# A change to a kernel

A Trainium2 kernel in Tile for eight cores. Each change is traced through the code before it is run; then its result is given, and at the end why.

## The inputs

From the reference program:

~~~python
D_MODEL = 2048
BATCH = 1
SEQ = 512
DEPTH = 1
MIX_WIDTH = D_MODEL
HG_DK = 128
HG_DV = 128
HG_HEADS = (MIX_WIDTH // 2) // HG_DV
HG_K = HG_HEADS * HG_DK
HG_V = HG_HEADS * HG_DV
GDN_DK = 128
GDN_DV = 128
GDN_HEADS = (MIX_WIDTH - HG_V) // GDN_DV
GDN_K = GDN_HEADS * GDN_DK
GDN_V = GDN_HEADS * GDN_DV
CONV_W = 4
CHUNK = 64
D_FF = 4 * D_MODEL
N_DIR = 2
EPS = 1e-6
IN_SPLITS = (HG_K, HG_K, HG_K, HG_V, HG_V,
             GDN_K, GDN_K, GDN_V, GDN_V,
             N_DIR * GDN_HEADS, N_DIR * GDN_HEADS)
IN_COLS = sum(IN_SPLITS)
kernel_name = "hymba_style_hgrn2_gated_deltanet_encoder_layer"
_first_inputs = setup_float32
_narrow_inputs = setup_float32
~~~

The reference program's inputs, by name, type and shape, before any split over the cores:

~~~text
x: bfloat16 [1, 512, 2048]
norm1_w: bfloat16 [1, 2048]
w_in: bfloat16 [1, 2048, 9248]
hg_lb_logits_fwd: bfloat16 [2, 1024]
hg_lb_logits_bwd: bfloat16 [2, 1024]
hg_norm_w: bfloat16 [1, 128]
gdn_conv_w: bfloat16 [1, 4, 3072]
gdn_a_log: bfloat16 [1, 2, 8]
gdn_dt_bias: bfloat16 [1, 2, 8]
gdn_norm_w: bfloat16 [1, 128]
w_out: bfloat16 [1, 2048, 2048]
norm2_w: bfloat16 [1, 2048]
w_mlp_in: bfloat16 [1, 2048, 8192]
w_mlp_out: bfloat16 [1, 8192, 2048]
final_norm_w: bfloat16 [2048]
~~~

## The kernel

This version passes the check below. Parts that the changes do not touch are left out, as marked.

~~~python
from contextlib import ExitStack
import numpy as np
import ml_dtypes
import concourse.bass as bass
import concourse.tile as tile
from concourse import mybir
ALL8 = ("core_a", "core_b", "hbm")
GROUPS = [list(range(8))]
BF = mybir.dt.bfloat16
F32 = mybir.dt.float32
U8 = mybir.dt.uint8
ACT = mybir.ActivationFunctionType
ALU = mybir.AluOpType
P, T, D, KT = 128, 512, 2048, 16
EPS = 1e-6
S_HQ, S_HFF, S_HFB, S_HI, S_HG, S_GQ, S_GK, S_GV, S_GZ = range(9)
def input_shard_spec():
    return {
        "hg_lb_logits_fwd": (None, ALL8),
        "hg_lb_logits_bwd": (None, ALL8),
        "gdn_a_log": (None, None, ALL8),
        "gdn_dt_bias": (None, None, ALL8),
# ... lines 23 to 28 left out
    }
def _const_bf():
    i = np.arange(P)
    ident = np.eye(P)
    s, t = i[:, None], i[None, :]
    neg_f = np.where(s <= t, 0.0, -1e9)
    neg_b = np.where(s >= t, 0.0, -1e9)
    tf, tb = s <= t, s >= t
    return np.concatenate([ident, neg_f, neg_b, tf, tb, ~tf, ~tb], 1).astype(ml_dtypes.bfloat16)
def _const_u8():
    r = np.arange(P)
    parts = []
# ... lines 41 to 52 left out
def kernel(tc, ins, outs):
    nc = tc.nc
    out = outs[0]
    V, S, G, PE = nc.vector, nc.scalar, nc.gpsimd, nc.tensor
# ... lines 57 to 61 left out
    with ExitStack() as top:
        wp = top.enter_context(tc.sbuf_pool(name="wp", bufs=1))
        cp = top.enter_context(tc.sbuf_pool(name="cp", bufs=1))
# ... lines 65 to 67 left out
        cq = ph1.enter_context(tc.sbuf_pool(name="cq", bufs=1))
        xst = ExitStack()
        xp = xst.enter_context(tc.sbuf_pool(name="xp", bufs=1))
        NB = {"s": 3, "h": 2, "a": 1}
        def psg(name, shape=(P, 512), dt=F32, tag="s"):
            return pp.tile(list(shape), dt, name=name, tag=tag, bufs=NB[tag])
        def psm(name, shape=(P, 512), dt=F32):
            return pp.tile(list(shape), dt, name=name, tag="mm", bufs=2)
        x = ins["x"]
        rows = cq.tile([64, P], BF, name="rows")
        cbf = cp.tile([P, cbf_np.shape[1]], BF, name="cbf")
        S.dma_start(out=cbf[:, 0:128], in_=cbf_d[:, 0:128])
        S.dma_start(out=rows[0:8, :], in_=ins["norm1_w"][0, :].rearrange("(a b) -> a b", b=P))
        S.preload_act_table_set("natural_log_exp_and_others")
        xq = xp.tile([P, 2, 1024], BF, name="xq")
# ... lines 83 to 85 left out
        ident = cbf[:, 0:128]
        neg = [cbf[:, 128:256], cbf[:, 256:384]]
        w_in = ins["w_in"]
        wst = {}
        EV = KT * 256 + 32
        pair = {}
        def load_stream(si):
            n_ = len(wst)
            if n_ % 2 == 0:
                pair[0] = winp.tile([P, EV], BF, name=f"wpair{n_ // 2}", tag=f"pair{n_ // 2}")
            t_ = pair[0][:, (n_ % 2) * 2048:(n_ % 2) * 2048 + 2048].rearrange("p (k c) -> p k c", c=P)
            nc.sync.dma_start(out=t_, in_=w_in[0, :, bass.ds(pid * P + si * 1024, P)].rearrange("(k p) c -> p k c", p=P))
            wst[si] = t_
        load_stream(S_GK)
        whi = winp.tile([P, KT, P], BF, name="whi", tag="whi")
        wba = winp.tile([P, KT, 32], BF, name="wba", tag="wba")
        scal = cq.tile([P, 4], BF, name="scal")
        nc.sync.dma_start(out=cbf[:, 128:], in_=cbf_d[:, 128:])
        rows2 = cq.tile([32, P], BF, name="rows2")
# ... lines 105 to 109 left out
        cu = cq.tile([P, cu_np.shape[1]], U8, name="cu")
        nc.sync.dma_start(out=cu[:], in_=cu_d[:, :])
        G.dma_start(out=rows2[12:14, :], in_=ins["norm2_w"][0, :].rearrange("(a b) -> a b", b=P))
        G.dma_start(out=rows2[14:15, :], in_=ins["hg_norm_w"][:, :])
        G.dma_start(out=rows2[15:16, :], in_=ins["gdn_norm_w"][:, :])
        G.dma_start(out=rows2[16:18, :], in_=ins["hg_lb_logits_fwd"][:, :])
        G.dma_start(out=rows2[18:20, :], in_=ins["hg_lb_logits_bwd"][:, :])
        tri = [cbf[:, 384:512], cbf[:, 512:640]]
        ntri = [cbf[:, 640:768], cbf[:, 768:896]]
        epsc = cp.tile([P, 2], F32, name="epsc")
        G.memset(epsc[:, 0:1], EPS)
        G.memset(epsc[:, 1:2], 128 * EPS)
        ones1 = cq.tile([P, P], BF, name="ones1")
        G.memset(ones1[:], 1.0)
        ones128 = cq.tile([P, P], BF, name="ones128")
        G.memset(ones128[:], 128.0)
        onesm = cp.tile([P, P], BF, name="onesm")
        G.memset(onesm[:], 1.0 / 128)
        zer = cq.tile([P, P], BF, name="zer")
        G.memset(zer[:], 0.0)
        rsF = cq.tile([P, T], BF, name="rsF")
        G.memset(rsF[:], 1.0)
        G.memset(rsF[:].rearrange("p (n c) -> p n c", c=128)[:, :, 0:1], 0.0)
        rsB = cq.tile([P, T], BF, name="rsB")
        G.memset(rsB[:], 1.0)
        G.memset(rsB[:].rearrange("p (n c) -> p n c", c=128)[:, :, 127:128], 0.0)
        rps = psg("rps", (P, 64), BF, "a")
        PE.transpose(rps[:, 0:8], rows[0:8, :], ident[0:8, 0:8])
        n1T = cq.tile([P, 8], F32, name="n1T")
        V.tensor_copy(n1T[:], rps[:, 0:8])
        def zero_bank(ap_):
            PE.matmul(ap_, zer[:], zer[:].unsqueeze(1).broadcast_to([P, 4, P]), start=True, stop=False, skip_group_check=True)
        hts = [winp.tile([P, 4, 2, 4, P], BF, name=f"ht{a}", tag=f"ht{a}") for a in range(2)]
        KA = [f * 8 + a * 4 + j for a in range(2) for j in range(4) for f in range(2)]
        KO = KA[::-1]
        def hk(kt):
            return hts[(kt % 8) // 4][:, :, kt // 8, kt % 4, :]
        ss1 = cp.tile([P, 4], F32, name="ss1")
        rstd1 = cp.tile([P, 1], F32, name="rstd1")
        junk = xp.tile([P, 1024], BF, name="junk")
        junk2 = xp.tile([P, 1024], BF, name="junk2")
        vhg = winp.tile([P, 4, P], BF, name="vhg")
        bg = winp.tile([P, 4, 4], F32, name="bg")
        hs = [xp.tile([P, 4, P], BF, name=f"hs{a}") for a in range(2)]
        bgp = psg("bgp", (P, 4, 32), tag="h")
        def bg_mm(a):
            for tt in range(4):
                for kt in KA[8 * a:8 * a + 8]:
                    PE.matmul(bgp[:, tt, :], hk(kt)[:, tt, :], wba[:, kt, :], start=a + tt == 0 and kt == KA[0], stop=kt == KA[-1], skip_group_check=True)
        ET_ = mybir.EngineType
        with tc.collective(replica_groups=GROUPS, shared_outs=[hts[0][:], hts[1][:]], sems=2) as cc, \
# ... lines 161 to 170 left out
            for a in range(2):
# ... lines 172 to 175 left out
                inc = cc.remote_dma_broadcast_einops(hts[a][:].rearrange("p t f j c -> p (t f) j c"), hs[a][:], remote_sem=cc.sems[a], repeat="R p j c -> S p R j c")
                cc.wait_inc(cc.sems[a], inc, acquire=[hts[a][:]])
            wps = psg("warm", tag="h")
            for i in range(10):
# ... lines 180 to 182 left out
            if True:
# ... lines 184 to 189 left out
                xown = cp.tile([P, 4, 256], BF, name="xown")
# ... lines 191 to 193 left out
                wo = wp.tile([P, KT, 256], BF, name="wo")
                nc.sync.dma_start(out=wo[:], in_=ins["w_out"][0].rearrange("(k p) c -> p k c", p=P))
                w1 = wp.tile([P, KT, 1024], BF, name="w1", tag="w1")
                for h in range(4):
                    nc.sync.dma_start(out=w1[:, 4 * h:4 * h + 4, :], in_=ins["w_mlp_in"][0, 512 * h:512 * h + 512, :].rearrange("(k p) c -> p k c", p=P))
                fnw = cp.tile([P, 256], BF, name="fnw")
                nc.sync.dma_start(out=fnw[:], in_=ins["final_norm_w"][0:256].partition_broadcast(P))
        xst.close()
        sp = ph1.enter_context(tc.sbuf_pool(name="sp", bufs=1, reuse_waits="tile"))
        rp2 = psg("rp2", (P, 64), BF, "a")
        PE.transpose(rp2[:, 0:20], rows2[0:20, :], ident[0:20, 0:20])
        cols = cp.tile([P, 20], F32, name="cols")
        V.tensor_copy(cols[:], rp2[:, 0:20])
        n2T = cols[:, 12:14]
        hgn, gdnn = cols[:, 14:15], cols[:, 15:16]
        CL = -40.0
        def tmp(name, tag, bufs):
            return sp.tile([P, T], F32, name=name, tag=tag, bufs=bufs)
        def proj(si, name, tag, bufs):
            ps = psm(name)
            for kt in KO:
                PE.matmul(ps[:], wst[si][:, kt, :], hk(kt), start=kt == KO[0], stop=kt == KO[-1])
            u = tmp(name + "_u", tag, bufs)
            with tc.high_priority(2000):
                V.tensor_scalar(u[:], ps[:], CL, None, op0=ALU.max)
            return u
        dg = cq.tile([P, 12, P], BF, name="dg")
        for i in (4, 5, 6, 7, 0, 1, 2, 3, 8, 9, 10, 11):
            V.tensor_scalar(dg[:, i, :], ident, cols[:, i:i + 1], None, op0=ALU.mult)
        def stream(si, name):
            ps = psm(name)
            ko = KA if si == S_GK else KO
            for kt in ko:
                PE.matmul(ps[:], wst[si][:, kt, :], hk(kt), start=kt == ko[0], stop=kt == ko[-1])
            u = sp.tile([P, T + 3], BF, name=name + "_pad", tag="upad", bufs=2)
            G.memset(u[:, 0:2], 0.0)
            G.memset(u[:, T + 2:T + 3], 0.0)
            with tc.high_priority(2000):
                S.copy(u[:, 2:T + 2], ps[:])
            return u
        def conv(u, name, cidx):
            pc = psg(name + "_c", tag="a")
            for j in range(4):
                PE.matmul(pc[:], dg[:, cidx * 4 + j, :], u[:, j:j + T], start=j == 0, stop=j == 3)
            return pc
        def conv_stream(si, name, cidx, outdt, pc=None):
# ... lines 240 to 243 left out
            o = uc if outdt == F32 else sp.tile([P, T], outdt, name=name + "_s")
# ... lines 245 to 251 left out
        def l2n(oe, name, ones, eps):
            o, rn = oe
            sq = sp.tile([P, T], BF, name=name + "_sq", tag="sq", bufs=2)
            S.activation(sq[:], o[:], ACT.Square)
            pn = psg(name + "_n", tag="a")
            PE.matmul(pn[:], ones[:], sq[:], start=True, stop=True)
            S.activation(rn[:], pn[:], ACT.Ln, bias=eps)
            S.activation(rn[:], rn[:], ACT.Exp, scale=-0.5)
            r = sp.tile([P, T], BF, name=name + "_nb")
            V.tensor_tensor(out=r[:], in0=o[:], in1=rn[:], op=ALU.mult)
            return r
        gk_u = sp.tile([P, T + 3], BF, name="gk_pad", tag="upad", bufs=2)
# ... lines 264 to 267 left out
        with tc.manual_schedule(engines={ET_.PE, ET_.Activation, ET_.DVE}):
# ... lines 269 to 281 left out
        kn_sq = sp.tile([P, T], BF, name="kn_sq", tag="sq", bufs=2)
        kn = sp.tile([P, T], BF, name="kn_nb")
# ... lines 284 to 297 left out
        beta = sp.tile([P, 4, 2], F32, name="beta")
# ... lines 299 to 302 left out
        nbeta = sp.tile([P, 4, 2], F32, name="nbeta")
        V.tensor_scalar(nbeta[:], beta[:], -1.0, None, op0=ALU.mult)
        za = sp.tile([P, 4, 2], F32, name="za")
        V.tensor_tensor(out=za[:], in0=bg[:, :, 2:4], in1=scal[:, 2:4].unsqueeze(1).broadcast_to([P, 4, 2]), op=ALU.add)
        ab = sp.tile([P, 4, 2], F32, name="ab")
        V.scalar_tensor_tensor(out=ab[:], in0=za[:], scalar=-1.0, in1=za[:], op0=ALU.mult, op1=ALU.max)
        S.activation(ab[:], ab[:], ACT.Exp, scale=-1.0)
        S.activation(ab[:], ab[:], ACT.Ln, bias=1.0)
        sfp = sp.tile([P, 4, 2], F32, name="sfp")
        V.scalar_tensor_tensor(out=sfp[:], in0=za[:], scalar=0.0, in1=ab[:], op0=ALU.max, op1=ALU.add)
        ea = sp.tile([P, 2], F32, name="ea")
        S.activation(ea[:], scal[:, 0:2], ACT.Exp)
        g = sp.tile([P, 2, 4], F32, name="g")
        V.scalar_tensor_tensor(out=g[:].rearrange("p d c -> p c d"), in0=sfp[:], scalar=-1.0,
                               in1=ea[:].unsqueeze(1).broadcast_to([P, 4, 2]), op0=ALU.mult, op1=ALU.mult)
        g3 = sp.tile([P, 3, 8], BF, name="g3")
        gr = sp.tile([P, 2, 8], F32, name="gr")
        gv = g[:].rearrange("p d c -> p (d c)")
        V.tensor_copy(g3[:, 0, :], gv)
        V.tensor_tensor(out=gr[:, 0, :], in0=gv, in1=g3[:, 0, :], op=ALU.subtract)
        V.tensor_copy(g3[:, 1, :], gr[:, 0, :])
        V.tensor_tensor(out=gr[:, 1, :], in0=gr[:, 0, :], in1=g3[:, 1, :], op=ALU.subtract)
        V.tensor_copy(g3[:, 2, :], gr[:, 1, :])
        pcg = psg("pcg", (P, 2, 3, 4))
        for d in range(2):
            for i_, lh in enumerate((tri[d], ntri[d], ones1[:])):
                for k_ in range(3):
                    PE.matmul(pcg[:, d, i_, :], lh, g3[:, k_, d * 4:d * 4 + 4], start=k_ == 0, stop=k_ == 2)
        ngc = sp.tile([P, 2, 4], F32, name="ngc")
        V.tensor_scalar(ngc[:], pcg[:, :, 0, :], -1.0, None, op0=ALU.mult)
        ec = sp.tile([P, 2, 3, 4], F32, name="ec")
        S.activation(ec[:], pcg[:], ACT.Exp)
        egB, ET = [], []
        for d in range(2):
            pb = psg(f"gcB{d}", (P, 4, P))
            for c in range(4):
                for k_ in range(3):
                    PE.matmul(pb[:, c, :], g3[:, k_, d * 4 + c:d * 4 + c + 1].broadcast_to([P, P]), tri[d], start=c + k_ == 0, stop=False, skip_group_check=True)
            e_ = sp.tile([P, T], BF, name=f"egB{d}")
            S.activation(e_[:], pb[:].rearrange("p c t -> p (c t)"), ACT.Exp)
            egB.append(e_)
            for c in range(4):
                PE.matmul(pb[:, c, :], ident, neg[d], start=False, stop=True, skip_group_check=True)
            et = sp.tile([P, 4, P], BF, name=f"ET{d}")
            for c in range(4):
                S.activation(et[:, c, :], pb[:, c, :], ACT.Exp, bias=ngc[:, d, c:c + 1])
            ET.append(et)
        xn2T = cp.tile([P, 2, 4, P], BF, name="xn2T")
        idf2 = cp.tile([P, P], F32, name="idf2")
        G.tensor_copy(idf2[:], ident)
        pG = psg("pG", (P, 4, P))
        for c in range(4):
            PE.matmul(pG[:, c, :], kn[:, c * P:(c + 1) * P], kn[:, c * P:(c + 1) * P], start=True, stop=True)
        nat = []
        for d in range(2):
            n_ = sp.tile([P, 4, P], BF, name=f"nat{d}")
# ... lines 359 to 364 left out
        kT = sp.tile([P, 4, P], BF, name="kT")
        S.copy(kT[:], pk[:])
        kd, kst = [], []
        for d in range(2):
            a_ = sp.tile([P, 4, P], BF, name=f"kd{d}")
            G.tensor_tensor(out=a_[:], in0=kT[:], in1=ec[:, d, 0, :].unsqueeze(2).broadcast_to([P, 4, P]), op=ALU.mult)
            b_ = sp.tile([P, 4, P], BF, name=f"kst{d}")
# ... lines 372 to 374 left out
        X, Z, Y = [], [], []
        with tc.issue_after(x_sent):
            for d in range(2):
                x_ = sp.tile([P, 4, P], BF, name=f"X{d}")
                z_ = sp.tile([P, 4, P], BF, name=f"Z{d}")
                y_ = sp.tile([P, 4, P], BF, name=f"Y{d}")
# ... lines 381 to 385 left out
                Y.append(y_)
        def colsel(t_, l, par):
            sz = 1 << l
            return t_[:].rearrange("p c (j b s) -> p (c j) b s", b=2, s=sz)[:, :, par, :]
        def lmask(l, kind):
            m = cu[:, (l * 2 + kind) * 64:(l * 2 + kind) * 64 + 64]
            return m
        def mview(ap_, l):
            return ap_.rearrange("p c (j s) -> p (c j) s", s=1 << l)
        cum = cq.tile([P, 14, 4, 64], U8, name="cum")
        with tc.issue_after(x_sent):
            G.tensor_copy(cum[:], cu[:, 0:896].rearrange("p (a b) -> p a b", b=64).unsqueeze(2).broadcast_to([P, 14, 4, 64]))
        def halfc(t_, l, par):
            return t_.rearrange("p (j b s) -> p j b s", b=2, s=1 << l)[:, :, par, :]
        for d in range(2):
# ... lines 401 to 430 left out
        dl = sp.tile([P, 2], F32, name="dl")
        V.tensor_tensor(out=dl[:], in0=cols[:, 16:20:2], in1=cols[:, 17:20:2], op=ALU.subtract)
        V.tensor_scalar(dl[:], dl[:], CL, None, op0=ALU.max)
        lbt = sp.tile([P, 2], F32, name="lbt")
        S.activation(lbt[:], dl[:], ACT.Exp, scale=-1.0)
        S.activation(lbt[:], lbt[:], ACT.Ln, bias=1.0)
        nlk = sp.tile([P, 2], F32, name="nlk")
        V.scalar_tensor_tensor(out=nlk[:], in0=dl[:], scalar=-1.0, in1=lbt[:], op0=ALU.mult, op1=ALU.subtract)
        S.activation(lbt[:], lbt[:], ACT.Exp, scale=-1.0)
        qx, kx, alph, Sref, aT = [], [], [], [], []
        scale_q = 128.0 ** -0.5
        hb_, hm_, hd_ = [], [], []
        for d, si in ((0, S_HFF), (1, S_HFB)):
# ... lines 444 to 463 left out
        vt = sp.tile([P, 4, P], BF, name="vt")
# ... lines 465 to 471 left out
        for d in range(2):
            qk_ = sp.tile([P, 4, P], BF, name=f"qkT{d}")
            V.tensor_tensor(out=qk_[:], in0=pQ[:], in1=ET[d][:], op=ALU.mult)
            qkT.append(qk_)
            qe_ = sp.tile([P, T], BF, name=f"qe{d}")
# ... lines 477 to 479 left out
        for d in range(2):
# ... lines 481 to 483 left out
            n_ = sp.tile([P, 4, P], BF, name=f"nw{d}")
# ... lines 485 to 490 left out
        vn = [sp.tile([P, 4, P], BF, name=f"vn{d}") for d in range(2)]
# ... lines 492 to 499 left out
        for step in range(4):
            for d in range(2):
# ... lines 502 to 505 left out
                nmm = 2 if step > 0 else 1
                def omm(lh, rh):
                    cnt_o[c] += 1
                    PE.matmul(po[:, c, :], lh, rh, start=step + d == 0, stop=cnt_o[c] == (4 if c in (1, 2) else 3), skip_group_check=True)
                if step > 0:
                    omm(Sb[d][:], qe[d][:, c * P:(c + 1) * P])
                if step < 3:
                    pkv = psg(f"pkv{step}{d}", (P, P), tag="a")
                    PE.matmul(pkv[:], kst[d][:, c, :], vn[d][:, c, :], start=True, stop=True)
                    sb_ = sp.tile([P, P], BF, name=f"S{step}{d}", tag=f"S{d}", bufs=2)
# ... lines 516 to 522 left out
        for tt in range(4):
# ... lines 524 to 527 left out
        KB = [[(1, 0, 1), (2, 0, 2), (3, 0, 3)], [(2, 3, 4), (1, 2, 4), (0, 0, 4)]]
        for d in range(2):
# ... lines 530 to 539 left out
            fx = sp.tile([P, 68], F32, name=f"fx{d}")
# ... lines 541 to 550 left out
            k_ = sp.tile([P, T], BF, name=f"kx{d}")
            S.activation(k_[:], m_[:], ACT.Exp, scale=-1.0, bias=nlk[:, d:d + 1])
            k4 = k_[:].rearrange("p (n c) -> p n c", c=32)
            ks_ = sp.tile([P, T], BF, name=f"ksx{d}", tag="ksx", bufs=1)
            G.tensor_tensor(out=ks_[:].rearrange("p (n c) -> p n c", c=32), in0=k4, in1=fx[:, 16:32].unsqueeze(2).broadcast_to([P, 16, 32]), op=ALU.mult)
            ko = {}
            for i, j0, j1 in KB[d]:
                ko[i] = sp.tile([P, 4, (j1 - j0) * 32], BF, name=f"ko{d}{i}")
# ... lines 559 to 566 left out
            kt_ = sp.tile([P, 4, P], BF, name=f"kxT{d}")
# ... lines 568 to 572 left out
            sr = sp.tile([P, 4, P], BF, name=f"Sref{d}")
            kv0, kv1, kv2 = [kvp[:, n, :] for n in rng]
            _, n1, n2 = rng
            st = 1 if d == 0 else -1
            S.copy(sr[:, n1, :], kv0)
            u_ = sp.tile([P, P], F32, name=f"U{d}")
            V.tensor_copy(u_[:], kv0)
            V.scalar_tensor_tensor(out=u_[:], in0=u_[:], scalar=fx[:, 32 + n1:33 + n1], in1=kv1, op0=ALU.mult, op1=ALU.add)
            G.tensor_copy(sr[:, n2, :], u_[:])
            V.scalar_tensor_tensor(out=sr[:, n2 + st, :], in0=u_[:], scalar=fx[:, 32 + n2:33 + n2], in1=kv2, op0=ALU.mult, op1=ALU.add)
            Sref.append(sr)
        uq = proj(S_HQ, "hq", "th", 8)
        Lq = tmp("Lq", "th", 8)
        S.activation(Lq[:], uq[:], ACT.Exp, scale=-1.0)
        S.activation(Lq[:], Lq[:], ACT.Ln, bias=1.0)
        pxo = psg("pxo", (P, 2, 4, P), BF, "a")
        for j in range(2):
            for tt in range(4):
                PE.transpose(pxo[:, j, tt, :], xown[:, tt, j * P:(j + 1) * P], ident)
            S.activation(xn2T[:, j], pxo[:, j], ACT.Copy, scale=n2T[:, j:j + 1])
        for d in range(2):
            df, fx, k_, ko = hd_[d], fxs[d], kxs[d], kos[d]
            V.tensor_tensor(out=df[:], in0=df[:], in1=Lq[:], op=ALU.subtract)
            S.activation(df[:], df[:], ACT.Exp)
            q_ = sp.tile([P, T], BF, name=f"qx{d}")
            V.scalar_tensor_tensor(out=q_[:], in0=uq[:], scalar=scale_q, in1=df[:], op0=ALU.mult, op1=ALU.mult)
            q4 = q_[:].rearrange("p (n c) -> p n c", c=32)
            qi = sp.tile([P, T], BF, name=f"qi{d}")
            G.tensor_tensor(out=qi[:].rearrange("p (n c) -> p n c", c=32), in0=q4, in1=fx[:, 0:16].unsqueeze(2).broadcast_to([P, 16, 32]), op=ALU.mult)
            qx.append(qi)
            pa = psg(f"pa{d}", (P, 4, P), tag="h")
            zero_bank(pa[:])
            for n in range(16):
                if d == 1 and n % 4 == 0:
                    continue
                o_ = (n % 4) * 32
                PE.matmul(pa[o_:o_ + 32, n // 4, o_:o_ + 32], k_[:, n * 32:n * 32 + 32], q_[:, n * 32:n * 32 + 32], start=False, stop=True, skip_group_check=True, tile_position=(0, o_))
            for i, j0, j1 in KB[d]:
                for c in range(4):
                    PE.matmul(pa[j0 * 32:j1 * 32, c, i * 32:i * 32 + 32], ko[i][:, c, :], q_[:, c * 128 + i * 32:c * 128 + i * 32 + 32], start=False, stop=True,
                              skip_group_check=True, tile_position=(0, j0 * 32))
            a_ = sp.tile([P, 4, P], BF, name=f"aT{d}")
            with tc.issue_after(x_sent):
                G.memset(a_[:], 0.0)
            V.copy_predicated(a_[:], cu[:, 896 + d * 128:1024 + d * 128].unsqueeze(1).broadcast_to([P, 4, P]), pa[:])
            aT.append(a_)
        poh = psg("po_hg", tag="h")
        zero_bank(poh[:].rearrange("p (c t) -> p c t", c=4))
        for p4 in range(4):
            PE.matmul(poh[:, p4 * P:(p4 + 1) * P], vhg[:, p4, :], aT[0][:, p4, :], start=False, stop=False, skip_group_check=True)
            PE.matmul(poh[:, p4 * P:(p4 + 1) * P], vhg[:, p4, :], aT[1][:, p4, :], start=False, stop=False, skip_group_check=True)
        for n in range(4):
            sl = slice(n * P, n * P + P)
            if n > 0:
                PE.matmul(poh[:, sl], Sref[0][:, n, :], qx[0][:, sl], start=False, stop=n == 3, skip_group_check=True)
            if n < 3:
                PE.matmul(poh[:, sl], Sref[1][:, n, :], qx[1][:, sl], start=False, stop=True, skip_group_check=True)
        mixh = [cp.tile([P, 2, P], BF, name=f"mixh{h}") for h in range(2)]
        mixg = [cp.tile([P, 2, P], BF, name=f"mixg{h}") for h in range(2)]
        HSEL = [slice(1, 3), slice(0, 4, 3)]
        def c4(t_):
            return t_.rearrange("p (c t) -> p c t", c=4)
        def norm_stat(po_ap, name, ptag):
            sq = sp.tile([P, T], BF, name=name + "_osq", tag="sq", bufs=2)
            S.activation(sq[:], po_ap, ACT.Square)
            pn = psg(name + "_on", tag=ptag)
            PE.matmul(pn[:], onesm[:], sq[:], start=True, stop=True)
            rn = tmp(name + "_orn", "tn", 2)
            S.activation(rn[:], pn[:], ACT.Ln, bias=epsc[:, 0:1])
            return rn
        def gate_h(ps_ap, u, L, w, nw_, h):
            uh, Lh, wh = c4(u[:])[:, HSEL[h], :], c4(L[:])[:, HSEL[h], :], c4(w[:])[:, HSEL[h], :]
            with tc.high_priority(1000):
                V.tensor_scalar(uh, ps_ap, CL, None, op0=ALU.max)
                S.activation(Lh, uh, ACT.Exp, scale=-1.0)
                S.activation(Lh, Lh, ACT.Ln, bias=1.0)
                V.tensor_scalar(wh, uh, nw_, None, op0=ALU.mult)
        def norm_end(po_ap, rn, L, w, dst, h):
            rh = c4(rn[:])[:, HSEL[h], :]
            V.scalar_tensor_tensor(out=rh, in0=rh, scalar=0.5, in1=c4(L[:])[:, HSEL[h], :], op0=ALU.mult, op1=ALU.add)
            S.activation(rh, rh, ACT.Exp, scale=-1.0)
            wh = c4(w[:])[:, HSEL[h], :]
            V.tensor_tensor(out=wh, in0=c4(po_ap)[:, HSEL[h], :], in1=wh, op=ALU.mult)
            V.tensor_tensor(out=dst, in0=wh, in1=rh, op=ALU.mult)
        pog = po[:].rearrange("p c t -> p (c t)")
        rng_ = norm_stat(pog, "gdn", "a")
        rnh = norm_stat(poh[:], "hgo", "h")
        ug = tmp("gz_u", "tg", 2)
        gL = sp.tile([P, T], F32, name="gz_L")
        gw = ug
        ps = psm("gz")
        for kt in KO:
            PE.matmul(ps[:], wst[S_GZ][:, kt, :], hk(kt), start=kt == KO[0], stop=kt == KO[-1])
        for h in range(2):
            gate_h(c4(ps[:])[:, HSEL[h], :], ug, gL, gw, gdnn, h)
            norm_end(pog, rng_, gL, gw, mixg[h][:], h)
        uh_ = tmp("hg_u", "tg", 2)
        hL = sp.tile([P, T], F32, name="hg_L")
        hw = uh_
        for h in range(2):
            ps = psm(f"hg{h}", (P, 2, P))
            for kt in KO:
                PE.matmul(ps[:], wst[S_HG][:, kt, :], hk(kt)[:, HSEL[h]], start=kt == KO[0], stop=kt == KO[-1])
            gate_h(ps[:], uh_, hL, hw, hgn, h)
            norm_end(poh[:], rnh, hL, hw, mixh[h][:], h)
        ph1.close()
        sp = top.enter_context(tc.sbuf_pool(name="s2", bufs=1, reuse_waits="tile"))
        w2 = [winp.tile([P, 16, 256], BF, name=f"w2_{h}", tag=f"ht{h}")[:] for h in range(2)] + [sp.tile([P, 16, 256], BF, name=f"w2_{h}")[:] for h in (2, 3)]
        def load_w2(h, eng):
            w2v = ins["w_mlp_out"][0].rearrange("(r f p) c -> p f r c", r=8, p=P)
            return [eng.dma_start(out=w2[h][:, 8 * j:8 * j + 8, :], in_=w2v[:, 2 * h + j, :, :]) for j in range(2)]
        ex = [winp.tile([P, EV], BF, name=f"ex1_{j}", tag=f"pair{j}") for j in range(2)]
        evg, evh = [[ex[j][:, h * 2048:(h + 1) * 2048].rearrange("p (r c t) -> p r c t", r=8, c=2) for h in range(2)] for j in range(2)]
        ev2 = [winp.tile([P, EV], BF, name=f"ev2_{h}", tag=f"pair{2 + h}")[:, 0:4096].rearrange("p (r j c t) -> p r j c t", r=8, j=2, c=2) for h in range(2)]
        x2 = sp.tile([P, 4, 256], F32, name="x2")
        ss2 = sp.tile([P, 4], F32, name="ss2")
        HT = [(1, 2), (0, 3)]
        ops = {}
        ssg = cp.tile([P, 8, 8], BF, name="ssg")
        x2s = [cp.tile([P, 2, 2, P], BF, name=f"x2s{h}") for h in range(2)]
        with tc.collective(replica_groups=GROUPS, shared_outs=[*evg, *evh, *ev2, ssg[:]], sems=7) as cc:
            for h in range(2):
                inc = cc.remote_dma_broadcast_einops(evg[h], mixg[h][:], remote_sem=cc.sems[h], repeat="R p c t -> S p R c t")
                cc.wait_inc(cc.sems[h], inc, acquire=[evg[h]])
            for h in range(2):
                inc = cc.remote_dma_broadcast_einops(evh[h], mixh[h][:], remote_sem=cc.sems[2 + h], repeat="R p c t -> S p R c t")
                cc.wait_inc(cc.sems[2 + h], inc, acquire=[evh[h]])
            for part in range(2):
                for h in range(2):
                    src = (evg, evh)[part][h]
                    for j in range(2):
                        if part == 0:
                            ops[h, j] = psg(f"op{h}{j}", (P, 2, P), tag="a" if h + j == 2 else "s")
                        for r in range(8):
                            PE.matmul(ops[h, j][:], wo[:, 8 * (1 - part) + r, j * P:(j + 1) * P], src[:, r, :, :],
                                      start=part == 0 and r == 0, stop=part == 1 and r == 7)
            for h in range(2):
                for j in range(2):
                    V.scalar_tensor_tensor(out=x2s[h][:, j, :, :], in0=ops[h, j][:], scalar=n2T[:, j:j + 1], in1=xn2T[:, j, HSEL[h], :], op0=ALU.mult, op1=ALU.add)
                inc = cc.remote_dma_broadcast_einops(ev2[h], x2s[h][:], remote_sem=cc.sems[4 + h], repeat="R p j c t -> S p R j c t")
                cc.wait_inc(cc.sems[4 + h], inc, acquire=[ev2[h]])
            with tc.issue_after(cc.last_trigger.ins):
                for h in range(4):
                    load_w2(h, G)
            for h in range(2):
                ox = sp.tile([P, 2, 2, P], F32, name=f"ox{h}", tag="ox", bufs=2)
                for j in range(2):
                    S.copy(ox[:, j], ops[h, j][:])
                for i_, tt in enumerate(HT[h]):
                    px = psg(f"x2T{tt}", (P, 2, P), tag="h")
                    for j in range(2):
                        PE.transpose(px[:, j, :], ox[:, j, i_, :], idf2[:])
                    V.tensor_tensor(out=x2[:, tt, :], in0=px[:].rearrange("p j c -> p (j c)"), in1=xown[:, tt, :], op=ALU.add)
                    jk2 = sp.tile([P, 256], F32, name=f"jk2{tt}", tag="jk2", bufs=2)
                    S.activation(jk2[:], x2[:, tt, :], ACT.Square, accum_out=ss2[:, tt:tt + 1])
            sss = cp.tile([P, 8], BF, name="sss")
            V.tensor_copy(sss[:, 0:4], ss2[:])
            V.tensor_tensor(out=sss[:, 4:8], in0=ss2[:], in1=sss[:, 0:4], op=ALU.subtract)
            inc = cc.remote_dma_broadcast_einops(ssg[:], sss[:], remote_sem=cc.sems[6], repeat="R p a -> S p R a")
            cc.wait_inc(cc.sems[6], inc, acquire=[ssg[:]])
        sst = sp.tile([P, 4], F32, name="sst")
        r2 = sp.tile([P, 4], F32, name="r2")
        hid = winp.tile([P, EV], BF, name="hid", tag="pair0")[:, 0:4096].rearrange("p (a b c) -> p a b c", a=2, b=8)
        hidg = [sp.tile([P, 8, 2, 256], BF, name=f"hidg{q_}")[:] for q_ in range(7)]
        hidg.append(winp.tile([P, EV], BF, name="hidg7", tag="pair1")[:, 0:4096].rearrange("p (a b c) -> p a b c", a=8, b=2))
        with tc.collective(replica_groups=GROUPS, shared_outs=hidg, sems=8) as cc:
            for h in range(2):
                for f in range(8):
                    ps = psm(f"mi{h}{f}", (P, 2, P))
                    for kt in range(KT):
                        PE.matmul(ps[:], w1[:, kt, f * P:(f + 1) * P], ev2[h][:, kt // 2, kt % 2], start=kt == 0, stop=kt == KT - 1)
                    rl = sp.tile([P, 256], F32, name=f"rl{h}{f}", tag="rl", bufs=2)
                    S.activation(rl[:], ps[:].rearrange("p c t -> p (c t)"), ACT.Relu)
                    V.tensor_tensor(out=hid[:, h, f, :], in0=rl[:], in1=rl[:], op=ALU.mult)
                    if f % 2:
                        q_ = h * 4 + f // 2
                        inc = cc.remote_dma_broadcast_einops(hidg[q_], hid[:, h, f - 1:f + 1, :], remote_sem=cc.sems[q_], repeat="R p f t -> S p R f t")
                        cc.wait_inc(cc.sems[q_], inc, acquire=[hidg[q_]])
            V.reduce_sum(sst[:], ssg[:].rearrange("p r (h t) -> p t r h", h=2), axis=mybir.AxisListType.XY)
            V.tensor_scalar(r2[:], sst[:], 1.0 / D, EPS, op0=ALU.mult, op1=ALU.add)
            V.reciprocal(r2[:], r2[:])
        fint = wp.tile([P, 4, 8, 258], BF, name="fint", tag="w1")
        ET_ = mybir.EngineType
        with tc.collective(replica_groups=GROUPS, shared_outs=[fint[:]], sems=4) as cc, \
                tc.manual_schedule(engines={ET_.PE, ET_.DVE, ET_.Activation}):
            def mlp_out(n_, tt):
                h, i_ = n_ // 2, n_ % 2
                ps = psg(f"mo{tt}", (P, 256))
                for q_ in range(4):
                    for fj in range(2):
                        for r in range(8):
                            PE.matmul(ps[:], hidg[h * 4 + q_][:, r, fj, i_ * P:(i_ + 1) * P], w2[q_][:, fj * 8 + r, :],
                                      start=q_ + fj + r == 0, stop=q_ == 3 and fj == 1 and r == 7)
                y = sp.tile([P, 256], F32, name=f"y{tt}", tag="y", bufs=2)
                V.scalar_tensor_tensor(out=y[:], in0=ps[:], scalar=r2[:, tt:tt + 1], in1=x2[:, tt, :], op0=ALU.mult, op1=ALU.add)
                fs = sp.tile([P, 258], BF, name=f"fs{tt}", tag="fs", bufs=4)
                jk = sp.tile([P, 256], F32, name=f"jk{tt}", tag="jk2", bufs=2)
                sf = sp.tile([P, 2], F32, name=f"sf{tt}", tag="sf", bufs=2)
                S.activation(jk[:], y[:], ACT.Square, accum_out=sf[:, 0:1])
                V.tensor_tensor(out=fs[:, 0:256], in0=y[:], in1=fnw[:], op=ALU.mult)
                V.tensor_copy(fs[:, 256:257], sf[:, 0:1])
                V.tensor_tensor(out=fs[:, 257:258], in0=sf[:, 0:1], in1=fs[:, 256:257], op=ALU.subtract)
                inc = cc.remote_dma_broadcast_einops(fint[:, n_], fs[:], remote_sem=cc.sems[n_], repeat="R p c -> S p R c")
                cc.wait_inc(cc.sems[n_], inc, acquire=[fint[:, n_]])
            def final(n_, tt):
                rf = sp.tile([P, 1], F32, name=f"rf{tt}", tag="rf", bufs=2)
                V.reduce_sum(rf[:], fint[:, n_, :, 256:258], axis=mybir.AxisListType.XY)
                S.activation(rf[:], rf[:], ACT.Ln, scale=1.0 / D, bias=epsc[:, 0:1])
                S.activation(rf[:], rf[:], ACT.Exp, scale=-0.5)
                o_ = sp.tile([P, 8, 256], BF, name=f"o{tt}", tag="o", bufs=2)
                V.tensor_scalar(o_[:, 0:4, :], fint[:, n_, 0:4, 0:256], rf[:, 0:1], None, op0=ALU.mult)
                S.activation(o_[:, 4:8, :], fint[:, n_, 4:8, 0:256], ACT.Copy, scale=rf[:, 0:1])
                nc.sync.dma_start(out=out[0, tt * P:(tt + 1) * P, 0:1024], in_=o_[:, 0:4, :].rearrange("p r c -> p (r c)"))
                nc.sync.dma_start(out=out[0, tt * P:(tt + 1) * P, 1024:2048], in_=o_[:, 4:8, :].rearrange("p r c -> p (r c)"))
# ... lines 787 to 793 left out
~~~

## The check

Each version is built for the chip and then run in the instruction-level simulator with its race detector on. The run must end, and the outputs must be finite and agree with the reference within bounds. A version can fail by a data race, a semaphore race, a deadlock, NaN or inf, wrong values, a read of memory that it has not written, or a refusal by the build. The simulator fills memory that was never written with NaN and refuses most reads of bytes that still belong to an earlier tile. Tile gives a tile its slot at its first write; tiles of one tag take their slots in the order in which the code first writes them, while other ready work may be reordered; a deadlock over slots is found when the kernel is built. The race detector takes semaphore waits and drains, with what follows from them, as order. Queue order serves between TensorE's matmuls and transposes, except in the row-tile case below; on another engine it does not order a compute instruction's write after an earlier compute instruction's read, whatever the distance. It also counts as data races, when nothing orders them, two engines on one PSUM bank and 32-partition quadrant, reads included; two matmuls from different row tiles of one tiling mode into one bank and quadrant; and two Pool instructions in which different Q7 cores both read or both write the same 16 partitions, the cores being counted from each operand's start partition. A wait on an engine's compute instruction covers its earlier compute instructions. Most reads of SBUF or PSUM bytes last written under another tensor's name are refused, padding included.

## Change 1, to the kernel above

~~~diff
--- before.py
+++ after.py
@@ -315,19 +315,17 @@
         g = sp.tile([P, 2, 4], F32, name="g")
         V.scalar_tensor_tensor(out=g[:].rearrange("p d c -> p c d"), in0=sfp[:], scalar=-1.0,
                                in1=ea[:].unsqueeze(1).broadcast_to([P, 4, 2]), op0=ALU.mult, op1=ALU.mult)
-        g3 = sp.tile([P, 3, 8], BF, name="g3")
+        g3 = sp.tile([P, 2, 8], BF, name="g3")
         gr = sp.tile([P, 2, 8], F32, name="gr")
         gv = g[:].rearrange("p d c -> p (d c)")
         V.tensor_copy(g3[:, 0, :], gv)
         V.tensor_tensor(out=gr[:, 0, :], in0=gv, in1=g3[:, 0, :], op=ALU.subtract)
         V.tensor_copy(g3[:, 1, :], gr[:, 0, :])
-        V.tensor_tensor(out=gr[:, 1, :], in0=gr[:, 0, :], in1=g3[:, 1, :], op=ALU.subtract)
-        V.tensor_copy(g3[:, 2, :], gr[:, 1, :])
         pcg = psg("pcg", (P, 2, 3, 4))
         for d in range(2):
             for i_, lh in enumerate((tri[d], ntri[d], ones1[:])):
-                for k_ in range(3):
-                    PE.matmul(pcg[:, d, i_, :], lh, g3[:, k_, d * 4:d * 4 + 4], start=k_ == 0, stop=k_ == 2)
+                for k_ in range(2):
+                    PE.matmul(pcg[:, d, i_, :], lh, g3[:, k_, d * 4:d * 4 + 4], start=k_ == 0, stop=k_ == 1)
         ngc = sp.tile([P, 2, 4], F32, name="ngc")
         V.tensor_scalar(ngc[:], pcg[:, :, 0, :], -1.0, None, op0=ALU.mult)
         ec = sp.tile([P, 2, 3, 4], F32, name="ec")
@@ -336,7 +334,7 @@
         for d in range(2):
             pb = psg(f"gcB{d}", (P, 4, P))
             for c in range(4):
-                for k_ in range(3):
+                for k_ in range(2):
                     PE.matmul(pb[:, c, :], g3[:, k_, d * 4 + c:d * 4 + c + 1].broadcast_to([P, P]), tri[d], start=c + k_ == 0, stop=False, skip_group_check=True)
             e_ = sp.tile([P, T], BF, name=f"egB{d}")
             S.activation(e_[:], pb[:].rearrange("p c t -> p (c t)"), ACT.Exp)
@@ -585,11 +583,6 @@
         Lq = tmp("Lq", "th", 8)
         S.activation(Lq[:], uq[:], ACT.Exp, scale=-1.0)
         S.activation(Lq[:], Lq[:], ACT.Ln, bias=1.0)
-        pxo = psg("pxo", (P, 2, 4, P), BF, "a")
-        for j in range(2):
-            for tt in range(4):
-                PE.transpose(pxo[:, j, tt, :], xown[:, tt, j * P:(j + 1) * P], ident)
-            S.activation(xn2T[:, j], pxo[:, j], ACT.Copy, scale=n2T[:, j:j + 1])
         for d in range(2):
             df, fx, k_, ko = hd_[d], fxs[d], kxs[d], kos[d]
             V.tensor_tensor(out=df[:], in0=df[:], in1=Lq[:], op=ALU.subtract)
@@ -602,27 +595,30 @@
             qx.append(qi)
             pa = psg(f"pa{d}", (P, 4, P), tag="h")
             zero_bank(pa[:])
-            for n in range(16):
-                if d == 1 and n % 4 == 0:
-                    continue
-                o_ = (n % 4) * 32
-                PE.matmul(pa[o_:o_ + 32, n // 4, o_:o_ + 32], k_[:, n * 32:n * 32 + 32], q_[:, n * 32:n * 32 + 32], start=False, stop=True, skip_group_check=True, tile_position=(0, o_))
-            for i, j0, j1 in KB[d]:
+            def diag():
+                for n in range(16):
+                    if d == 1 and n % 4 == 0:
+                        continue
+                    o_ = (n % 4) * 32
+                    PE.matmul(pa[o_:o_ + 32, n // 4, o_:o_ + 32], k_[:, n * 32:n * 32 + 32], q_[:, n * 32:n * 32 + 32], start=False, stop=True, skip_group_check=True, tile_position=(0, o_))
+            if d == 0:
+                diag()
+            for i, j0, j1 in KB[d][::-1]:
                 for c in range(4):
                     PE.matmul(pa[j0 * 32:j1 * 32, c, i * 32:i * 32 + 32], ko[i][:, c, :], q_[:, c * 128 + i * 32:c * 128 + i * 32 + 32], start=False, stop=True,
                               skip_group_check=True, tile_position=(0, j0 * 32))
+            if d == 1:
+                diag()
             a_ = sp.tile([P, 4, P], BF, name=f"aT{d}")
             with tc.issue_after(x_sent):
                 G.memset(a_[:], 0.0)
             V.copy_predicated(a_[:], cu[:, 896 + d * 128:1024 + d * 128].unsqueeze(1).broadcast_to([P, 4, P]), pa[:])
             aT.append(a_)
         poh = psg("po_hg", tag="h")
-        zero_bank(poh[:].rearrange("p (c t) -> p c t", c=4))
-        for p4 in range(4):
-            PE.matmul(poh[:, p4 * P:(p4 + 1) * P], vhg[:, p4, :], aT[0][:, p4, :], start=False, stop=False, skip_group_check=True)
-            PE.matmul(poh[:, p4 * P:(p4 + 1) * P], vhg[:, p4, :], aT[1][:, p4, :], start=False, stop=False, skip_group_check=True)
-        for n in range(4):
+        for n in (1, 2, 0, 3):
             sl = slice(n * P, n * P + P)
+            PE.matmul(poh[:, sl], vhg[:, n, :], aT[0][:, n, :], start=n == 1, stop=False, skip_group_check=True)
+            PE.matmul(poh[:, sl], vhg[:, n, :], aT[1][:, n, :], start=False, stop=False, skip_group_check=True)
             if n > 0:
                 PE.matmul(poh[:, sl], Sref[0][:, n, :], qx[0][:, sl], start=False, stop=n == 3, skip_group_check=True)
             if n < 3:
@@ -632,49 +628,42 @@
         HSEL = [slice(1, 3), slice(0, 4, 3)]
         def c4(t_):
             return t_.rearrange("p (c t) -> p c t", c=4)
-        def norm_stat(po_ap, name, ptag):
-            sq = sp.tile([P, T], BF, name=name + "_osq", tag="sq", bufs=2)
-            S.activation(sq[:], po_ap, ACT.Square)
-            pn = psg(name + "_on", tag=ptag)
+        def gate_stream(si, name, nw_, h):
+            ps = psm(f"{name}{h}", (P, 2, P))
+            for kt in KO:
+                PE.matmul(ps[:], wst[si][:, kt, :], hk(kt)[:, HSEL[h]], start=kt == KO[0], stop=kt == KO[-1])
+            u = sp.tile([P, 2, P], F32, name=f"{name}_u{h}", tag="tg", bufs=4)
+            L = sp.tile([P, 2, P], F32, name=f"{name}_L{h}", tag="tL", bufs=4)
+            with tc.high_priority(1000):
+                V.tensor_scalar(u[:], ps[:], CL, None, op0=ALU.max)
+                S.activation(L[:], u[:], ACT.Exp, scale=-1.0)
+                S.activation(L[:], L[:], ACT.Ln, bias=1.0)
+                V.tensor_scalar(u[:], u[:], nw_, None, op0=ALU.mult)
+            return u, L
+        def norm(po_ap, name, ptag, uL, dst, h):
+            w, L = uL
+            pa_ = c4(po_ap)[:, HSEL[h], :]
+            sq = sp.tile([P, 2, P], BF, name=f"{name}_osq{h}", tag="sq2", bufs=2)
+            S.activation(sq[:], pa_, ACT.Square)
+            V.tensor_tensor(out=w[:], in0=pa_, in1=w[:], op=ALU.mult)
+            pn = psg(f"{name}_on{h}", (P, 2, P), tag=ptag)
             PE.matmul(pn[:], onesm[:], sq[:], start=True, stop=True)
-            rn = tmp(name + "_orn", "tn", 2)
+            rn = sp.tile([P, 2, P], F32, name=f"{name}_orn{h}", tag="tn", bufs=2)
             S.activation(rn[:], pn[:], ACT.Ln, bias=epsc[:, 0:1])
-            return rn
-        def gate_h(ps_ap, u, L, w, nw_, h):
-            uh, Lh, wh = c4(u[:])[:, HSEL[h], :], c4(L[:])[:, HSEL[h], :], c4(w[:])[:, HSEL[h], :]
-            with tc.high_priority(1000):
-                V.tensor_scalar(uh, ps_ap, CL, None, op0=ALU.max)
-                S.activation(Lh, uh, ACT.Exp, scale=-1.0)
-                S.activation(Lh, Lh, ACT.Ln, bias=1.0)
-                V.tensor_scalar(wh, uh, nw_, None, op0=ALU.mult)
-        def norm_end(po_ap, rn, L, w, dst, h):
-            rh = c4(rn[:])[:, HSEL[h], :]
-            V.scalar_tensor_tensor(out=rh, in0=rh, scalar=0.5, in1=c4(L[:])[:, HSEL[h], :], op0=ALU.mult, op1=ALU.add)
-            S.activation(rh, rh, ACT.Exp, scale=-1.0)
-            wh = c4(w[:])[:, HSEL[h], :]
-            V.tensor_tensor(out=wh, in0=c4(po_ap)[:, HSEL[h], :], in1=wh, op=ALU.mult)
-            V.tensor_tensor(out=dst, in0=wh, in1=rh, op=ALU.mult)
+            V.scalar_tensor_tensor(out=rn[:], in0=rn[:], scalar=0.5, in1=L[:], op0=ALU.mult, op1=ALU.add)
+            S.activation(rn[:], rn[:], ACT.Exp, scale=-1.0)
+            V.tensor_tensor(out=dst, in0=w[:], in1=rn[:], op=ALU.mult)
         pog = po[:].rearrange("p c t -> p (c t)")
-        rng_ = norm_stat(pog, "gdn", "a")
-        rnh = norm_stat(poh[:], "hgo", "h")
-        ug = tmp("gz_u", "tg", 2)
-        gL = sp.tile([P, T], F32, name="gz_L")
-        gw = ug
-        ps = psm("gz")
-        for kt in KO:
-            PE.matmul(ps[:], wst[S_GZ][:, kt, :], hk(kt), start=kt == KO[0], stop=kt == KO[-1])
         for h in range(2):
-            gate_h(c4(ps[:])[:, HSEL[h], :], ug, gL, gw, gdnn, h)
-            norm_end(pog, rng_, gL, gw, mixg[h][:], h)
-        uh_ = tmp("hg_u", "tg", 2)
-        hL = sp.tile([P, T], F32, name="hg_L")
-        hw = uh_
-        for h in range(2):
-            ps = psm(f"hg{h}", (P, 2, P))
-            for kt in KO:
-                PE.matmul(ps[:], wst[S_HG][:, kt, :], hk(kt)[:, HSEL[h]], start=kt == KO[0], stop=kt == KO[-1])
-            gate_h(ps[:], uh_, hL, hw, hgn, h)
-            norm_end(poh[:], rnh, hL, hw, mixh[h][:], h)
+            ug = gate_stream(S_GZ, "gz", gdnn, h)
+            uh_ = gate_stream(S_HG, "hg", hgn, h)
+            norm(pog, "gdn", "a", ug, mixg[h][:], h)
+            norm(poh[:], "hgo", "h", uh_, mixh[h][:], h)
+        pxo = psg("pxo", (P, 2, 4, P), BF, "a")
+        for j in range(2):
+            for tt in range(4):
+                PE.transpose(pxo[:, j, tt, :], xown[:, tt, j * P:(j + 1) * P], ident)
+            S.activation(xn2T[:, j], pxo[:, j], ACT.Copy, scale=n2T[:, j:j + 1])
         ph1.close()
         sp = top.enter_context(tc.sbuf_pool(name="s2", bufs=1, reuse_waits="tile"))
         w2 = [winp.tile([P, 16, 256], BF, name=f"w2_{h}", tag=f"ht{h}")[:] for h in range(2)] + [sp.tile([P, 16, 256], BF, name=f"w2_{h}")[:] for h in (2, 3)]
@@ -688,48 +677,31 @@
         ss2 = sp.tile([P, 4], F32, name="ss2")
         HT = [(1, 2), (0, 3)]
         ops = {}
+        ox = [sp.tile([P, 2, 2, P], F32, name=f"ox{h}") for h in range(2)]
         ssg = cp.tile([P, 8, 8], BF, name="ssg")
         x2s = [cp.tile([P, 2, 2, P], BF, name=f"x2s{h}") for h in range(2)]
-        with tc.collective(replica_groups=GROUPS, shared_outs=[*evg, *evh, *ev2, ssg[:]], sems=7) as cc:
+        with tc.collective(replica_groups=GROUPS, shared_outs=[*evg, *evh, *ev2], sems=6) as cc:
             for h in range(2):
-                inc = cc.remote_dma_broadcast_einops(evg[h], mixg[h][:], remote_sem=cc.sems[h], repeat="R p c t -> S p R c t")
-                cc.wait_inc(cc.sems[h], inc, acquire=[evg[h]])
+                for i_, (ev, mx) in enumerate(((evg, mixg), (evh, mixh))):
+                    inc = cc.remote_dma_broadcast_einops(ev[h], mx[h][:], remote_sem=cc.sems[2 * h + i_], repeat="R p c t -> S p R c t")
+                    cc.wait_inc(cc.sems[2 * h + i_], inc, acquire=[ev[h]])
             for h in range(2):
-                inc = cc.remote_dma_broadcast_einops(evh[h], mixh[h][:], remote_sem=cc.sems[2 + h], repeat="R p c t -> S p R c t")
-                cc.wait_inc(cc.sems[2 + h], inc, acquire=[evh[h]])
-            for part in range(2):
-                for h in range(2):
-                    src = (evg, evh)[part][h]
+                for j in range(2):
+                    ops[h, j] = psg(f"op{h}{j}", (P, 2, P), tag="a" if h + j == 2 else "s")
+                for part, src in enumerate((evg[h], evh[h])):
                     for j in range(2):
-                        if part == 0:
-                            ops[h, j] = psg(f"op{h}{j}", (P, 2, P), tag="a" if h + j == 2 else "s")
                         for r in range(8):
                             PE.matmul(ops[h, j][:], wo[:, 8 * (1 - part) + r, j * P:(j + 1) * P], src[:, r, :, :],
                                       start=part == 0 and r == 0, stop=part == 1 and r == 7)
-            for h in range(2):
                 for j in range(2):
                     V.scalar_tensor_tensor(out=x2s[h][:, j, :, :], in0=ops[h, j][:], scalar=n2T[:, j:j + 1], in1=xn2T[:, j, HSEL[h], :], op0=ALU.mult, op1=ALU.add)
                 inc = cc.remote_dma_broadcast_einops(ev2[h], x2s[h][:], remote_sem=cc.sems[4 + h], repeat="R p j c t -> S p R j c t")
                 cc.wait_inc(cc.sems[4 + h], inc, acquire=[ev2[h]])
+                for j in range(2):
+                    S.copy(ox[h][:, j], ops[h, j][:])
             with tc.issue_after(cc.last_trigger.ins):
                 for h in range(4):
                     load_w2(h, G)
-            for h in range(2):
-                ox = sp.tile([P, 2, 2, P], F32, name=f"ox{h}", tag="ox", bufs=2)
-                for j in range(2):
-                    S.copy(ox[:, j], ops[h, j][:])
-                for i_, tt in enumerate(HT[h]):
-                    px = psg(f"x2T{tt}", (P, 2, P), tag="h")
-                    for j in range(2):
-                        PE.transpose(px[:, j, :], ox[:, j, i_, :], idf2[:])
-                    V.tensor_tensor(out=x2[:, tt, :], in0=px[:].rearrange("p j c -> p (j c)"), in1=xown[:, tt, :], op=ALU.add)
-                    jk2 = sp.tile([P, 256], F32, name=f"jk2{tt}", tag="jk2", bufs=2)
-                    S.activation(jk2[:], x2[:, tt, :], ACT.Square, accum_out=ss2[:, tt:tt + 1])
-            sss = cp.tile([P, 8], BF, name="sss")
-            V.tensor_copy(sss[:, 0:4], ss2[:])
-            V.tensor_tensor(out=sss[:, 4:8], in0=ss2[:], in1=sss[:, 0:4], op=ALU.subtract)
-            inc = cc.remote_dma_broadcast_einops(ssg[:], sss[:], remote_sem=cc.sems[6], repeat="R p a -> S p R a")
-            cc.wait_inc(cc.sems[6], inc, acquire=[ssg[:]])
         sst = sp.tile([P, 4], F32, name="sst")
         r2 = sp.tile([P, 4], F32, name="r2")
         hid = winp.tile([P, EV], BF, name="hid", tag="pair0")[:, 0:4096].rearrange("p (a b c) -> p a b c", a=2, b=8)
@@ -748,13 +720,25 @@
                         q_ = h * 4 + f // 2
                         inc = cc.remote_dma_broadcast_einops(hidg[q_], hid[:, h, f - 1:f + 1, :], remote_sem=cc.sems[q_], repeat="R p f t -> S p R f t")
                         cc.wait_inc(cc.sems[q_], inc, acquire=[hidg[q_]])
+        fint = wp.tile([P, 4, 8, 258], BF, name="fint", tag="w1")
+        with tc.collective(replica_groups=GROUPS, shared_outs=[fint[:], ssg[:]], sems=5) as cc, \
+                tc.manual_schedule(engines={ET_.PE, ET_.DVE, ET_.Activation}):
+            for h in range(2):
+                for i_, tt in enumerate(HT[h]):
+                    px = psg(f"x2T{tt}", (P, 2, P), tag="h")
+                    for j in range(2):
+                        PE.transpose(px[:, j, :], ox[h][:, j, i_, :], idf2[:])
+                    V.tensor_tensor(out=x2[:, tt, :], in0=px[:].rearrange("p j c -> p (j c)"), in1=xown[:, tt, :], op=ALU.add)
+                    jk2 = sp.tile([P, 256], F32, name=f"jk2{tt}", tag="jk2", bufs=2)
+                    S.activation(jk2[:], x2[:, tt, :], ACT.Square, accum_out=ss2[:, tt:tt + 1])
+            sss = cp.tile([P, 8], BF, name="sss")
+            V.tensor_copy(sss[:, 0:4], ss2[:])
+            V.tensor_tensor(out=sss[:, 4:8], in0=ss2[:], in1=sss[:, 0:4], op=ALU.subtract)
+            inc = cc.remote_dma_broadcast_einops(ssg[:], sss[:], remote_sem=cc.sems[4], repeat="R p a -> S p R a")
+            cc.wait_inc(cc.sems[4], inc, acquire=[ssg[:]])
             V.reduce_sum(sst[:], ssg[:].rearrange("p r (h t) -> p t r h", h=2), axis=mybir.AxisListType.XY)
             V.tensor_scalar(r2[:], sst[:], 1.0 / D, EPS, op0=ALU.mult, op1=ALU.add)
             V.reciprocal(r2[:], r2[:])
-        fint = wp.tile([P, 4, 8, 258], BF, name="fint", tag="w1")
-        ET_ = mybir.EngineType
-        with tc.collective(replica_groups=GROUPS, shared_outs=[fint[:]], sems=4) as cc, \
-                tc.manual_schedule(engines={ET_.PE, ET_.DVE, ET_.Activation}):
             def mlp_out(n_, tt):
                 h, i_ = n_ // 2, n_ % 2
                 ps = psg(f"mo{tt}", (P, 256))
~~~

### Trace

1. Hunks in diff order.
 - g split: `g3` becomes [P,2,8]; the third residual and its matmuls into `pcg` and `pb` go.
 - `pxo` (PSUM tag "a") leaves the spot before the `pa` loop.
 - `pa{d}`: the diagonal matmuls become `diag()`; `KB[d]` is reversed; for d=1 `diag()` comes last.
 - `poh`: `zero_bank` goes, `start=n == 1`, order 1,2,0,3.
 - Norm and gate code: per half, tags "tg" and "tL" (4), "tn" and "sq2" (2), PSUM "mm", "a", "h"; `pxo` now follows.
 - First collective: 6 semaphores, sends interleaved, `ox` a list filled there.
 - x2 transposes, `ss2`, `sss`, the `ssg` broadcast and `r2` move into the third collective (5 semaphores, manual schedule); the second `ET_` definition goes.

2. g split. Rows 0 and 1 of `g3` are written by `V.tensor_copy(g3[:, 0, :], gv)` and `V.tensor_copy(g3[:, 1, :], gr[:, 0, :])`. The loops read k_ = 0,1 only, the `pcg` one with `stop=k_ == 1`. `gr[:, 1, :]` is neither written nor read. Is a two-term split accurate enough? Two bf16 terms carry about 16 bits, a relative error near 2^-17 in each g. For a chunk sum of magnitude 100 the exponent moves by under 1e-3, below the bf16 rounding (2^-9) of `egB` and `ET`. In `ET` the bias `ngc` and `pb` come from the same `g3`, so their errors largely agree. Small beside what the bf16 outputs already lose.

3. `pb` start flag: `start=c + k_ == 0` fires at c=0,k_=0 alone and clears the bank's bits; c=1,k_=0 finds clear bits and overwrites; k_=1 adds. The dropped trip k_=2 carried no flag.

4. `pa`. `zero_bank(pa[:])` writes all 512 columns on 128 partitions with start=True, so every bit is set and every later matmul adds onto zero or onto another partial sum. Addition commutes, so the new order changes at most fp32 rounding. Does the order bring a row-tile conflict? Every `tile_position` has row 0 and the contraction is 128 partitions, so only column tiles differ. For d=1 reversed: (0,0,4) is 128 wide at 0, (1,2,4) 64 at 64, (2,3,4) 32 at 96, then the diagonals. Queue order serves there. `diag` closes over `pa`, `k_`, `q_`, `d` and is called in the same trip, before any is rebound.

5. `poh` without `zero_bank`. Is stale or NaN data added? First trip n=1: `vhg[:, 1, :]` has 128 columns, so the output covers four quadrants; start=True clears the bits of the whole 2 KiB bank and writes columns 128–255. The PSUM page of the Trainium skill says the cleared region is the bank on the quadrants written. The aT[1], Sref[0] and Sref[1] matmuls add there. n=2: the aT[0] matmul meets clear bits in columns 256–383 and overwrites; the rest add. n=0: columns 0–127 overwritten, then aT[1] and Sref[1]. n=3: columns 384–511, then aT[1] and Sref[0]. All 512 columns get written, with one start in the bank.

6. Could the scheduler issue n=2's first matmul ahead of n=1's? Both need `vhg` and `aT[0]`, and one `V.copy_predicated(a_[:], ...)` covers all chunks of `aT[0]`, so neither is ready sooner for want of an operand. They touch one bank of one tensor on TensorE, where they keep queue order, n=1 first. `po` with `start=step + d == 0` depends on the same property. An overtake does not follow from the printed lines.

7. Gates. `hk(kt)` is [P,4,P]; `[:, HSEL[h]]` gives [P,2,P] at chunks 1,2 or 0,3, matching `ps` (P,2,P). "mm" order is gz0, hg0, gz1, hg1 over two slots; gz1 needs only gz0's read by `V.tensor_scalar(u[:], ps[:], CL, ...)`, which waits on nothing later. "tg" and "tL" each have four slots for four tiles, so nothing is reused. The in-place multiply of `u` after the Exp read on ScalarE is a cross-engine write-after-read on one tile, which Tile orders with a semaphore.

8. Norm. `pa_` is a 2-chunk view of `po` or `poh`. ScalarE squares it, then VectorE multiplies it: two engines on one bank, which Tile serializes within a tensor. Only one PSUM input appears in `V.tensor_tensor(out=w[:], in0=pa_, in1=w[:], ...)`, as VectorE requires. "tn" and "sq2" take tiles gdn0, hgo0, gdn1, hgo1; the third waits for the first's last reader, which comes earlier in code. ph1 space: "tg" stays 4 KiB, `gz_L` and `hg_L` (4 KiB) become "tL" (4 KiB), "tn" falls 4 to 2 KiB, "sq2" adds 1 KiB. No growth.

9. PSUM tag "a" (one slot): gdn_on0, gdn_on1, `pxo`, op11. The first three are released by an Ln or by the xn2T Copies, and none of those waits for a later "a" tile. Tag "h": `poh` stays live through hgo_on1, and hgo_on0 and hgo_on1 share the other slot in turn. This needs `po` outside "a" and "h". Its allocation is left out, but the old code held `po` live across gdn_on in "a" and `poh` across hgo_on in "h", so neither tag had room for it. Is `pxo` late for a reader? `xn2T` is first read by the x2s instruction in the next phase. Its sources `xown` and `n2T` live in `cp`.

10. First collective. Semaphore index 2h+i_ runs 0,1,2,3, and 4+h gives 4,5, within 6. Sends follow production order gdn0, hgo0, gdn1, hgo1. op00, op01, op10 take "s" and op11 "a", three slots and one. In each `ops[h, j]`, start falls at part 0,r 0 and stop at part 1,r 7. `S.copy(ox[h][:, j], ops[h, j][:])` follows VectorE's read and frees the bank. `ox0` and `ox1` take 4 KiB, as the two-buffer tag did. `cc.last_trigger` is still the ev2[1] send.

11. Third collective. `ET_` is bound before the first collective and not rebound in the printed code. Semaphores: fint uses 0..3, ssg 4; sems=5. `ssg`'s readers and writers have all left the first collective, so listing it here gives its handshake here.

12. Deadlock in the manual order? PE: four transpose pairs, then mlp_out. x2T0 waits for VectorE's add of x2T1, which precedes it. VectorE: adds, `sss`, reduce_sum (waits on ssg from all cores), then mlp_out's reads. ScalarE: Squares first, feeding `ss2`. Each core's ssg send depends on its own transposes and Squares and on the peers' readiness. Readiness may include `fint`'s slot, so release of `w1` by the mi matmuls; those need `ev2` and "mm" slots, never ssg or r2. "mo" tiles (three "s" slots) may stall behind reduce_sum, which needs nothing from mlp_out. No cycle forms.

13. Data for the moved reads: `ox[h]` is written before the second collective, `idf2` and `xown` are in `cp`, and `x2` columns are written before mlp_out reads them. `r2` is written by tensor_scalar and reciprocal before mlp_out's `scalar=r2[:, tt:tt + 1]`. "jk2" is shared by jk2{tt} and jk{tt}, written by ScalarE in code order. Lines 787 to 793, which call mlp_out and final, are left out and unchanged.

14. Weighing. No certain fault appeared. The riskiest new access is the flagless write of `poh` columns without a zeroed bank, closed by `start=n == 1` on the first matmul, which covers all four quadrants. Next is ssg under the manual schedule, closed by the order of `sss` before `reduce_sum` on VectorE. The forecast is that the version passes.

Verdict before the run: it passes the check (chance of passing: 86 in 100).

### Result

The version passed the check.

## Why change 1 passed

A near version read memory that it had not written, or went out of bounds:

~~~text
concourse.bass_interp.WorkerFailure: Worker process crashed during simulation: 1 (exit code 1), 2 (exit code 1), 3 (exit code 1), 4 (exit code 1), 5 (exit code 1), 6 (exit code 1), 7 (exit code 1), 8 (exit code 1)
Worker 1 raised RuntimeError: Attempt to read data for psum tensor pa0_1126 (id: 67) accessed memory that's potentially conflicting with
- hip_956 (line 73, id: 61)
- kv0_1049 (line 73, id: 63)
~~~

From that version to this one:

~~~diff
--- before.py
+++ after.py
@@ -126,4 +126,6 @@
         onesm = cp.tile([P, P], BF, name="onesm")
         G.memset(onesm[:], 1.0 / 128)
+        zer = cq.tile([P, P], BF, name="zer")
+        G.memset(zer[:], 0.0)
         rsF = cq.tile([P, T], BF, name="rsF")
         G.memset(rsF[:], 1.0)
@@ -136,4 +138,6 @@
         n1T = cq.tile([P, 8], F32, name="n1T")
         V.tensor_copy(n1T[:], rps[:, 0:8])
+        def zero_bank(ap_):
+            PE.matmul(ap_, zer[:], zer[:].unsqueeze(1).broadcast_to([P, 4, P]), start=True, stop=False, skip_group_check=True)
         hts = [winp.tile([P, 4, 2, 4, P], BF, name=f"ht{a}", tag=f"ht{a}") for a in range(2)]
         KA = [f * 8 + a * 4 + j for a in range(2) for j in range(4) for f in range(2)]
@@ -591,4 +595,5 @@
             qx.append(qi)
             pa = psg(f"pa{d}", (P, 4, P), tag="h")
+            zero_bank(pa[:])
             def diag():
                 for n in range(16):
@@ -596,10 +601,10 @@
                         continue
                     o_ = (n % 4) * 32
-                    PE.matmul(pa[o_:o_ + 32, n // 4, o_:o_ + 32], k_[:, n * 32:n * 32 + 32], q_[:, n * 32:n * 32 + 32], start=d == 0 and n < 4, stop=True, skip_group_check=True, tile_position=(0, o_))
+                    PE.matmul(pa[o_:o_ + 32, n // 4, o_:o_ + 32], k_[:, n * 32:n * 32 + 32], q_[:, n * 32:n * 32 + 32], start=False, stop=True, skip_group_check=True, tile_position=(0, o_))
             if d == 0:
                 diag()
             for i, j0, j1 in KB[d][::-1]:
                 for c in range(4):
-                    PE.matmul(pa[j0 * 32:j1 * 32, c, i * 32:i * 32 + 32], ko[i][:, c, :], q_[:, c * 128 + i * 32:c * 128 + i * 32 + 32], start=d == 1 and i == 0 and c == 0, stop=True,
+                    PE.matmul(pa[j0 * 32:j1 * 32, c, i * 32:i * 32 + 32], ko[i][:, c, :], q_[:, c * 128 + i * 32:c * 128 + i * 32 + 32], start=False, stop=True,
                               skip_group_check=True, tile_position=(0, j0 * 32))
             if d == 1:
~~~

The place most easily broken is `pa`, whose matmul order this change rewrites. For neither d do `KB[d]` and the diagonals together write every 32 by 32 block, yet `V.copy_predicated(a_[:], ..., pa[:])` reads the whole bank. In this version `zero_bank(pa[:])` first writes all 512 columns on 128 partitions under `pa`'s own name, so the later flagless matmuls add onto zeros and the read meets only `pa`'s bytes.

The near version lacked that call and set `start=d == 0 and n < 4` or `start=d == 1 and i == 0 and c == 0`. A start clears bits, not data, so unwritten blocks kept bytes of earlier tiles. Its message says so: the read of `pa0_1126` met bytes of `hip_956` and `kv0_1049`. For d=0 the unwritten blocks are those below the diagonal ones, since `KB[0]`, read as (i, j0, j1), has j0 = 0 and j1 = i for i = 1 to 3 and so fills only blocks above the diagonal. The deciding rule is the check's: most reads of bytes last written under another name are refused.

`poh` needs no zeroing: for each n the two `vhg` matmuls write a full 128 by 128 block, and n=1's start clears the bank's bits on all four quadrants, which is the zero region the PSUM page states.

On a chip. No chip run of this version is shown, and a pass in the simulator leaves that open.

The trace in hindsight. The forecast was right. Step 4 decided it: `zero_bank(pa[:])` "writes all 512 columns on 128 partitions". It treated that only as a matter of adding and did not mention the whole-bank read by `V.copy_predicated`, so the near version's risk is only partly closed. Step 14 ranked `poh` as riskiest. 

The trace counts its "first" and "third" collectives from the end of `ph1`; the kernel's collective that fills `hts` comes before them.

Steps 9 and 13 rest partly on left-out lines (`po`, the calls of mlp_out and final). The run settles the doubts about two-term accuracy, `poh` order, slots and the third collective in the simulator only.

To carry over. When matmuls that fill part of a PSUM bank are reordered or their start flags changed, list the blocks written against the range a later instruction reads; start clears bits, not data, so a block that is read but that nobody writes needs a write under that tile's name, such as a zeroing matmul, or has to be left out of the read.
